# A change to a kernel

A Trainium2 kernel in raw Bass. Each change is traced through the code before it is run; then its result is given, and at the end why.

## The inputs

From the reference program:

~~~python
D_MODEL = 1024
BATCH = 1
SEQ = 256
DEPTH = 1
CHUNK = 64
D_MIX = D_MODEL
ATTN_HEADS = 8
ATTN_KV_HEADS = 2
HEAD_DIM = 64
ATTN_GROUP = ATTN_HEADS // ATTN_KV_HEADS
WINDOW = 128
WIN_CHUNKS = WINDOW // CHUNK
BAND = (WIN_CHUNKS + 1) * CHUNK
D_ATTN = ATTN_HEADS * HEAD_DIM
D_KV = ATTN_KV_HEADS * HEAD_DIM
POOL_WINDOWS = (2, 4, 8, 16)
POOL_GROUPS = len(POOL_WINDOWS)
D_POOL = D_MIX - D_ATTN
POOL_GROUP_DIM = D_POOL // POOL_GROUPS
D_IN = D_ATTN + 2 * D_KV + D_POOL
REL_BUCKETS = 32
REL_MAX_DIST = 128
PEER_KEYS = 128
PEER_EXPERTS = PEER_KEYS * PEER_KEYS
PEER_HEADS = 8
PEER_TOPK = 16
PEER_QDIM = 256
PEER_HALF = PEER_QDIM // 2
PEER_TOKEN_BLOCK = 128
EPS = 1e-6
NEG_INF = -1e30
N_HEADS = 8
HEAD_DIM_2 = D_MODEL // N_HEADS
ATTN_WIDTH = N_HEADS * HEAD_DIM_2
ROT_DIM = HEAD_DIM_2 // 4
ROPE_THETA = 500000.0
MOBA_BLOCK = 256
MOBA_TOPK = 3
Q_CHUNK = 32
LRU_WIDTH = D_MODEL
LRU_BLOCKS = 4
LRU_BLOCK_WIDTH = LRU_WIDTH // LRU_BLOCKS
CONV_WIDTH = 4
LRU_C = 8.0
def setup_inputs(seed=0):
    out = dict(first_inputs(seed))
    for name, value in second_inputs(seed + 1).items():
        if name != "x":
            out[name + "_2"] = value
    return out
def setup_inputs(seed=0):
    import zlib
    import numpy as np
    out = dict(_drawn_inputs(seed))
    spreads = {}
    factors = {'norm1_g': 3.441,
     'q_norm_g': 8.0,
     'k_norm_g': 8.0,
     'attn_sinks': 8.0,
     'pool_scale': 11.863,
     'norm2_g': 56.696,
     'b_rg_a_2': 64.0,
     'b_rg_i_2': 64.0,
     'rel_bias': 3.382,
     'attn_pre_norm_2': 6.232,
     'attn_post_norm_2': 32.027,
     'conv_b_2': 43.223,
     'mlp_pre_norm_2': 28.8,
     'mlp_post_norm_2': 33.855}
    for name, (base, spread) in spreads.items():
        noise = np.random.default_rng([zlib.crc32(name.encode()), seed]).standard_normal(out[name].shape)
        drawn = base * np.exp(spread * noise) if base else spread * noise
        out[name] = jnp.asarray(drawn.astype(out[name].dtype))
    for name, factor in factors.items():
        out[name] = (out[name] * factor).astype(out[name].dtype)
    return out
~~~

## The kernel

This version passes the check below. Parts that the changes do not touch are left out, as marked.

~~~python
import itertools
import math
from contextlib import ExitStack
import numpy as np
import concourse.bass as bass
from concourse import mybir
F32 = mybir.dt.float32
F32R = mybir.dt.float32r
U32 = mybir.dt.uint32
ALU = mybir.AluOpType
ACT = mybir.ActivationFunctionType
AX = mybir.AxisListType.X
P = 128
SEQ = 256
NT = SEQ // P
D = 1024
NC_ = D // P
EPS = 1e-6
NEG = -1e30
FLT_LOW = -3.0e38
HEADS = 8
KV = 2
HD = 64
# ... lines 24 to 28 left out
PH = 8
TOPK = 16
NKEYS = 128
SLOTS = NT * TOPK
TOPK_STAGES = 16
ROT = 32
HD2 = 128
RING = 4
SPLIT = 4
AHEAD = 3
QUERIES_FIRST = 2
LAST = 6
SLOTS_PER_QUERY = 8
LATE_FROM = 20
RESIDUAL_AT = 99
FIRST_QUERY_SLOTS = (12, 16)
GRING = 8
# ... lines 46 to 57 stand in the diff
def turn_of(n):
    return n if n < HELD[0] else n - len(HELD)
def bc(ap, axis, n):
    a = ap.unsqueeze(axis)
    shape = list(a.shape)
    shape[axis] = n
    return a.broadcast_to(shape)
def topk_at(h, t):
    return (2 * h + t if h < 2 else h + 2) * TOPK_STAGES
def gates_at(h, t):
    return 2 * h + t + 1 if h < 2 else h + 3
def xn_at(k, t, half=1):
    return 1 + 2 * t + half if k == 1 else 5 if t == 0 else 6 + half
# ... lines 71 to 77 left out
def p_at(b, t, hh=0):
    return 4 + t if b else 1 if t == 0 else 2 + hh
HALVES = [slice(0, 512), slice(512, 1024)]
# ... lines 81 to 85 left out
def build(nc, A, out):
    ctx = ExitStack()
    with ctx:
        def sb(name, shape, dt=F32):
            return ctx.enter_context(nc.sbuf_tensor(name, shape, dt))
# ... lines 91 to 93 left out
        def banks(b, n=1):
            return ps[:, b:b + n, :].rearrange("p b n -> p (b n)")
        ring = sb("ring", [P, RING, 1024])
        held = sb("held", [P, len(HELD), 1024])
# ... lines 98 to 103 stand in the diff
            pass
        sb("arena_lower", [P, 8192])
        late_hl = sb("late_hl", [P, 2, 2, NC_, P], F32R)
        yT = sb("yT", [P, 2, NC_, SEQ], F32R)
        with nc.sbuf_tensor("arena2", [P, 6144], F32) as arena2:
# ... lines 109 to 111 left out
        bias = sb("bias", [P, HEADS, SEQ])
        causal = sb("causal", [P, SEQ])
        prob = sb("prob", [P, 3072])
        row_gain = sb("row_gain", [P, D])
        ident = sb("ident", [P, P])
# ... lines 117 to 129 left out
        rinv = sb("rinv", [P, NT])
        acts = sb("acts", [P, 2 * SLOTS])
        gel = sb("gel", [P, 2 * SLOTS])
# ... lines 133 to 136 left out
        def view(buf, at, *dims):
            n = math.prod(dims)
            names = " ".join(f"d{i}" for i in range(len(dims)))
            return buf[:, at:at + n].rearrange(
                f"p ({names}) -> p {names}", **{f"d{i}": v for i, v in enumerate(dims)})
# ... lines 142 to 159 left out
        q_rows = [view(arena, 3072, SEQ), view(prob, 2560, SEQ)]
        q0T = [view(arena, 3328, 2, P), qpT[:, 0, :, P:SEQ]]
        onehot = view(arena, 12288, REL_N)[0:32]
        projT = view(arena, 0, 48, SEQ)
        rg_w = view(arena, 12288, 4, 1024)
# ... lines 165 to 170 stand in the diff
        rope_cos = bias[0:ROT, 0, :]
        rope_sin = bias[0:ROT, 1, :]
        swapped = [projT[0:ROT, 16:24, :], prob[0:ROT, 0:2048].rearrange("p (h s) -> p h s", h=8)]
        a_buf = projT[:, 16:24, :]
        a_sq = view(arena, 12288, 8, SEQ)
# ... lines 176 to 189 left out
        diag = view(prob, 0, GRING, P)
        eq = view(prob, 1024, 4, TOPK, TOPK)
        vals = sb("vals", [P, NT, 2, TOPK])
        ixu = sb("ixu", [P, 4, TOPK], U32)
        ixf = sb("ixf", [P, 4, TOPK])
        best = sb("best", [P, NT, TOPK])
        posu = sb("posu", [P, NT, TOPK], U32)
        poshl = sb("poshl", [P, NT, 2, TOPK], U32)
# ... lines 198 to 209 stand in the diff
        cols_ld, sinks_ld, pool_ld, row_ld, cst_ld, subk_ld = map(
            sem, ("cols_ld", "sinks_ld", "pool_ld", "row_ld", "cst_ld", "subk_ld"))
        rel_st, bias_ld, out_st = map(sem, ("rel_st", "bias_ld", "out_st"))
        w_ready = [sem(f"w_ready{i}") for i in range(RING)]
        held_ld = [sem(f"held_ld{i}") for i in range(len(HELD))]
        w_used, w_hi, w_lo, rgw_ld = map(sem, ("w_used", "w_hi", "w_lo", "rgw_ld"))
# ... lines 216 to 218 left out
        sq_done, root_done, inv_done = map(sem, ("sq_done", "root_done", "inv_done"))
        new_mean_step = sem("new_mean_step")
        part_sq, gained_done, first_half_done = map(sem, ("part_sq", "gained_done", "first_half_done"))
        xn_done, tr_done, xT_act, xT_dve = map(sem, ("xn_done", "tr_done", "xT_act", "xT_dve"))
# ... lines 223 to 225 left out
        rg_done, proj_evac, gated_evac = map(sem, ("rg_done", "proj_evac", "gated_evac"))
# ... lines 227 to 229 left out
        q0_mm, q0_rows, q0_turned, q0_evac = map(sem, ("q0_mm", "q0_rows", "q0_turned", "q0_evac"))
        sc0_done, sc0_evac, half_sq = map(sem, ("sc0_done", "sc0_evac", "half_sq"))
# ... lines 232 to 237 left out
        sc_done, sc_evac = sem("sc_done"), sem("sc_evac")
        tk, half_decoded, first_index = sem("tk"), sem("half_decoded"), sem("first_index")
        ex_done, gates_done = sem("ex_done"), sem("gates_done")
        uv_ready = [sem(f"uv_ready{i}") for i in range(GRING)]
        v_apart = [sem(f"v_apart{i}") for i in range(APART)]
        dots_done, gel_done, w_done, diag_made, v_used = map(
# ... lines 244 to 249 stand in the diff
        conv_step, a_done, th_done, lru_step, sqrt_done, hl_done, hid_sq = map(
            sem, ("conv_step", "a_done", "th_done", "lru_step", "sqrt_done", "hl_done", "hid_sq"))
        hl_hi, hl_lo, hid_hi = sem("hl_hi"), sem("hl_lo"), sem("hid_hi")
        gt_step, merged_done, sums_done = sem("gt_step"), sem("merged_done"), sem("sums_done")
        post_step, hid_done = map(sem, ("post_step", "hid_done"))
# ... lines 255 to 261 left out
        def small(k, t):
            at = 448 + 16 * k + 8 * t
# ... lines 264 to 281 left out
        def raw(n):
            at = held[:, n - HELD[0], :] if n in HELD else ring[:, turn_of(n) % RING, :]
            return at.rearrange("p (c n) -> p c n", n=P)
        def up_main(m):
            return banks(m % 4)[:, 0:SEQ]
        def up_rest(m):
# ... lines 288 to 293 stand in the diff
        def uv_slot(n):
            return uv_ring[:, uv_at[n % GRING], :]
        def hold(eng, s, value):
# ... lines 297 to 301 left out
        def _(sp_):
            sp_.dma_start(x[:, 0, 0:512], A["x"][:, 0, 0:512]).then_inc(x_half, 16)
            sp_.dma_start(x[:, 0, 512:D], A["x"][:, 0, 512:D]).then_inc(x_ld[0], 16)
            sp_.dma_start(ring[:, 0, :], A["weights"][0]).then_inc(w_ready[0], 16)
            sp_.dma_start(x[:, 1, :], A["x"][:, 1, :]).then_inc(x_ld[1], 16)
# ... lines 307 to 314 stand in the diff
            for n in range(RING, HELD[0]):
                next_weight(n)
                if n == W_PQ + 5:
                    for k, m in enumerate(HELD):
                        sp_.dma_start(held[:, k, :], A["weights"][m]).then_inc(held_ld[k], 16)
                if n == 10:
                    sp_.dma_start(pool_w[:], A["pool_w"]).then_inc(pool_ld, 16)
                    sp_.dma_start(band[:], A["band"]).then_inc(pool_ld, 16)
                if n == 12:
# ... lines 324 to 329 stand in the diff
                    n = W_X2 + s
                    sp_.wait_ge(w_lo, j * RING + (n - RING + 1))
                    at = turn_of(n) % RING
                    sp_.dma_start(ring[:, at, :], A["weights"][j * RING + n]).then_inc(w_ready[at], 16)
        @block.gpsimd
        def _(pool):
            pool.memset(ident[:], 0.0).then_inc(const_ready, 1)
# ... lines 337 to 346 left out
            def split_lo(n, i=None, step=8):
                if i is None:
                    pool.wait_ge(w_hi, n + 1)
                else:
                    hold(pool, w_hi, i * step + (n + 1))
                pair = split_pair(n)
                pool.tensor_tensor(pair[:, 1], raw(n), pair[:, 0].bitcast(F32), ALU.subtract).then_inc(w_lo, 1)
            pool.wait_ge(w_lo, FIRST_LO_DVE)
            for n in range(FIRST_LO_DVE, W_PQ + QUERIES_FIRST):
                split_lo(n)
            def gather(h, c):
                n = h * SLOTS + c
                if n >= GRING:
# ... lines 360 to 371 stand in the diff
                        pool.wait_ge(band_mm, 2)
                    if h == 0 and c == 0:
                        pool.wait_ge(first_index, 2)
                    elif h < 2 and (c == TOPK or c == (h == 0)):
                        pool.wait_ge(half_decoded, 9 * (2 * h + c // TOPK + 1))
                    elif h < 2 and c % (TOPK // 2) == 0:
                        pool.wait_ge(tk, topk_at(h, c // TOPK) + TOPK_STAGES)
                    elif c == 0:
                        pool.wait_ge(tk, topk_at(h, 0) + TOPK_STAGES)
                    if h == 0 and c == 2:
                        pool.wait_ge(pv_done, 4)
                    if h == 0 and c == 4:
                        pool.wait_ge(w_used, W_OUT + 2)
# ... lines 385 to 394 stand in the diff
                split_lo(n)
            with pool.Fori(0, (W_MLP - W_X2) // 8 - 1) as i:
                for n in range(W_X2 + 8, W_X2 + 16):
                    split_lo(n, i)
            with pool.Fori(0, (W_END - W_MLP) // 16) as i:
# ... lines 400 to 402 left out
        def _(act):
            act.dma_start(cols[:], A["cols"]).then_inc(cols_ld, 16)
            act.dma_start(onehot[:], A["onehot"]).then_inc(cst_ld, 16)
            act.dma_start(rel_sb[:], A["rel_bias"]).then_inc(cst_ld, 16)
            def square_sum(t, src):
                act.activation(xn[:, t, :], src, ACT.Square, accum_out=ssq[:, t:t + 1]).then_inc(sq_done, 1)
# ... lines 409 to 416 left out
            def square_root(r, t):
# ... lines 418 to 425 left out
                act.activation(root[:, t:t + 1], ssq[:, t:t + 1], ACT.Sqrt, bias=eps,
                               scale=1.0 / D).then_inc(root_done, 1)
            def first_half_square(r, t, src):
                act.activation(xn[:, t, 0:512], src, ACT.Square, accum_out=part_ssq[:, t:t + 1]).then_inc(part_sq, 1)
                act.wait_ge(part_sq, part_at(r, t) + 1)
                act.activation(part_eps[:, t:t + 1], part_ssq[:, t:t + 1], ACT.Identity,
                               bias=mlp_eps[:, t:t + 1] if r == 4 else eps_col[:],
                               scale=1.0 / D).then_inc(part_sq, 1)
            def second_half_square(t, src):
                act.activation(xn[:, t, 512:D], src, ACT.Square, accum_out=ssq[:, t:t + 1]).then_inc(sq_done, 1)
            def split_hi(n, i=None, step=8):
                def at(value, scale):
                    return value if i is None else i * scale + value
                if n in HELD:
                    act.wait_ge(held_ld[n - HELD[0]], 16)
                else:
                    act.wait_ge(w_ready[turn_of(n) % RING], at(16 * (turn_of(n) // RING + 1), step // RING * 16))
                if n >= SPLIT and n not in OWN_HOME:
                    act.wait_ge(w_used, at(PRIOR.get(n, n - SPLIT) + 1, step))
                act.activation(split_pair(n)[:, 0], raw(n), ACT.Identity).then_inc(w_hi, 1)
            def evac_xT(k, t, gain, chunks=range(NC_)):
                n = group_of(k, t)
                for c in chunks:
                    if c % n == 0:
                        act.wait_ge(tr_done, turned_at(k, t, c + n - 1))
                    i = act.activation(xT[:, 0, c, t * P:(t + 1) * P], turned_chunk(k, t, c), ACT.Identity,
                                       scale=1.0 if gain is None else cols[:, gain + c:gain + c + 1])
# ... lines 453 to 547 left out
            def pooled_out(t):
                act.wait_ge(band_mm, t + 1)
                for g in range(4):
                    act.activation(yT[:, 0, 4 + g, t * P:(t + 1) * P], banks(1 if t else 6)[:, g * P:(g + 1) * P], ACT.Identity,
                                   scale=cols[:, C_PS + g:C_PS + g + 1]).then_inc(pool_evac, 1)
# ... lines 553 to 565 left out
            def mix_first_square(t):
                act.wait_ge(mix_added, 2 * t + 1)
                act.activation(xn[:, t, 0:512], x[:, t, 0:512], ACT.Square,
                               accum_out=half_ssq[:, t:t + 1]).then_inc(half_sq, 1)
                act.wait_ge(half_sq, 2 * t + 1)
                act.activation(half_eps[:, t:t + 1], half_ssq[:, t:t + 1], ACT.Identity, bias=eps_col[:],
                               scale=1.0 / D).then_inc(half_sq, 1)
            def mix_second_square(t):
                act.wait_ge(mix_added, 2 * t + 2)
                act.activation(xn[:, t, 512:D], x[:, t, 512:D], ACT.Square,
                               accum_out=ssq[:, t:t + 1]).then_inc(sq_done, 1)
# ... lines 577 to 581 left out
            def query(m):
                act.wait_ge(w_used, W_PQ + m + 1)
                act.activation(qpT[:, m // 2 % 2, m % 2, :], banks((F_PQ + m) % 2)[:, 0:SEQ],
                               ACT.Identity).then_inc(proj_evac, 1)
            def first_queries(t):
                if t == 0:
                    act.wait_ge(q0_mm, 1)
                else:
                    act.wait_ge(w_used, W_PQ + 2)
# ... lines 591 to 595 left out
            def first_scores(t):
                act.wait_ge(sc0_done, t + 1)
                act.copy(sc_head0[:, t * SEQ:(t + 1) * SEQ], banks(6 * t)[:, SEQ:2 * SEQ]).then_inc(sc0_evac, 1)
            def scores_out(hh):
                act.wait_ge(sc_done, hh)
                act.activation(sc_all[:, hh, :], banks(6 + hh % 2), ACT.Identity).then_inc(sc_evac, 1)
            def gate_exps(h, tiles=range(NT)):
                act.wait_ge(tk, topk_at(h, tiles[0]) + 9)
                act.wait_ge(inv_done, norm_at(1, tiles[-1]) + 1)
# ... lines 605 to 612 stand in the diff
                    act.activation(xn[:, 0, :], banks(2, 2), ACT.Square, accum_out=ssq[:, 0:1]).then_inc(sq_done, 1)
                else:
                    act.wait_ge(first_half_done, 1)
                    first_half_square(2, 1, banks(4))
                    act.wait_ge(v_used, PH * SLOTS)
                    second_half_square(1, banks(5))
            def weights(n, count, turn):
                act.wait_ge(dots_done, n + count)
                act.activation(gel[:, turn_cols(n, count)], acts[:, turn_cols(n, count)], ACT.Gelu).then_inc(gel_done, 1)
                if n >= PH * SLOTS - LAST:
                    return
                h, c = divmod(n, SLOTS)
# ... lines 625 to 638 stand in the diff
                    weights(n, 2, n // 2 + 1)
                    return
                weights(n, 1, 0)
                if n == PH * SLOTS - 4:
# ... lines 643 to 671 left out
            for h in range(PH):
                for p in range(SLOTS // 2):
# ... lines 674 to 689 left out
                    late, step = divmod(h * SLOTS + 2 * p - LATE_FROM, SLOTS_PER_QUERY)
                    m = QUERIES_FIRST + 2 + late
                    if late >= 0 and step == 0 and m < 2 * PH - AHEAD:
                        split_hi(W_PQ + m + AHEAD)
                    if late > 0 and step == 2 and m <= 2 * PH and m % 2 == 0:
# ... lines 695 to 702 stand in the diff
                        act.dma_start(rope_sin, A["rope_sin"]).then_inc(cst_ld, 16)
                    if h == PH - 1 and p == 10:
                        x2_square(0)
# ... lines 706 to 715 left out
            for m in range(8):
                split_hi(W_X2 + m + AHEAD)
                act.wait_ge(w_used, W_X2 + m + 1)
                act.activation(xc[:, m, :], banks((F_X2 + m) % 2)[:, 0:SEQ], ACT.Identity,
                               scale=cols[:, C_CW + 24 + m:C_CW + 25 + m],
                               bias=cols[:, C_CB + m:C_CB + m + 1]).then_inc(proj_evac, 1)
# ... lines 722 to 725 left out
            def swap_rows(n):
                act.wait_ge(proj_evac, F_QK2 + 8 * n + 8)
# ... lines 728 to 857 left out
        def _(dve):
# ... lines 859 to 874 left out
            def split_lo(pair, c, src):
                return dve.tensor_tensor(pair[:, 1, c, :], src, pair[:, 0, c, :].bitcast(F32), ALU.subtract)
# ... lines 877 to 1059 left out
            def topk_stage(h, stage, tiles=(0, 1), ks=slice(0, TOPK)):
                lanes = [(2 * t + half, t, half) for t in tiles for half in range(2)]
                rs = slice(2 * tiles[0], 2 * tiles[-1] + 2)
                ts = slice(tiles[0], tiles[-1] + 1)
# ... lines 1064 to 1071 left out
                else:
                    dve.wait_ge(tk, topk_at(h, tiles[0]) + stage)
# ... lines 1074 to 1092 left out
                elif stage == 6:
                    for t in tiles:
                        i = dve.max(best[:, t, 0:8], cand[:, t, :])
                elif stage == 7:
                    for t in tiles:
# ... lines 1098 to 1104 stand in the diff
                        i = dve.max(best[:, t, 8:16], cand2[:, t, :])
                elif stage == 9:
                    for t in tiles:
                        i = dve.max_index(posu[:, t, 8:16], best[:, t, 8:16], cand2[:, t, :])
                else:
                    i = decode(h, stage - 10, tiles, ks)
                i.then_inc(tk, 1)
            half = TOPK // 2
            NEXT_STEPS = (range(0, 3), range(3, 6), range(6, 10), range(10, 13))
            def first_eight(h, t):
                small = cand2[:, t, 0:half * half]
                pair, top = slice(2 * t, 2 * t + 2), slice(0, half)
                def step(k, i):
# ... lines 1118 to 1121 left out
                dve.wait_ge(tk, topk_at(h, t) + 2)
                if h == 0 and t == 0:
                    dve.tensor_copy(posf[:, 0, :, 0:1], ixu[:, 0:2, 0:1]).then_inc(first_index, 1)
                    dve.wait_ge(first_index, 1)
                    dve.scalar_tensor_tensor(out=idx_all[:, 0, 0:1], in0=posf[:, 0, 0, 0:1], scalar=float(NKEYS),
                                             in1=posf[:, 0, 1, 0:1], op0=ALU.mult, op1=ALU.add).then_inc(first_index, 1)
# ... lines 1128 to 1143 left out
            def next_eight(h, t, steps):
                for k in steps:
                    if k < 4:
                        topk_stage(h, k + 2, (t,))
# ... lines 1148 to 1154 stand in the diff
                        topk_stage(h, k + 3, (t,), slice(half, TOPK))
            def make_gates(h, tiles=(0, 1)):
# ... lines 1157 to 1168 stand in the diff
                    first_eight(0, 1)
                elif h == 0 and 5 <= p < 9:
                    next_eight(0, 1, NEXT_STEPS[p - 5])
# ... lines 1172 to 1179 left out
                elif h == 1 and 1 <= p < 5:
                    next_eight(1, 1, NEXT_STEPS[p - 1])
                elif h == 1 and 5 <= p < 12:
                    for stage in range((0, 2, 4, 6, 8, 10, 13)[p - 5], (2, 4, 6, 8, 10, 13, 16)[p - 5]):
# ... lines 1184 to 1199 stand in the diff
                if last < 0:
                    expert_dot(h, c)
                    expert_dot(h, c + 1)
# ... lines 1203 to 1207 left out
                    expert_dot(h, c + 1)
                    last_diagonal(h, c + 1, last + 1)
            def last_diagonal(h, c, last):
# ... lines 1211 to 1217 stand in the diff
            first_eight(0, 0)
            next_eight(0, 0, range(0, 2))
            pooled_lo(1)
# ... lines 1221 to 1223 left out
            dve.wait_ge(xn_done, xn_at(1, 0))
# ... lines 1225 to 1234 left out
            for h in range(PH):
                for p in range(SLOTS // 2):
                    if h == 0 and p < 3:
                        continue
                    expert_pair(h, p)
                    if h == 0 and p == 5:
                        rstd(1, 1)
                        normalised(1, with_gain=True)
                    if h == 0 and p == 7:
                        make_gates(0, (1,))
                    if h == 0 and p == 15:
# ... lines 1246 to 1251 stand in the diff
                        keep_sums(0)
                    if h == PH - 1 and p == 15:
# ... lines 1254 to 1261 stand in the diff
            keep_sums(1)
            for m in range(8):
                for back in (1, 2, 3):
                    if back == 1:
                        dve.wait_ge(proj_evac, F_X2 + m + 1)
                    else:
                        dve.wait_ge(conv_step, 3 * m + back - 1)
                    dve.scalar_tensor_tensor(out=xc[:, m, back:], in0=banks((F_X2 + m) % 2)[:, 0:SEQ - back],
                                             scalar=cols[:, C_CW + 8 * (3 - back) + m:C_CW + 8 * (3 - back) + m + 1],
                                             in1=xc[:, m, back:], op0=ALU.mult, op1=ALU.add).then_inc(conv_step, 1)
            dve.wait_ge(cst_ld, 64)
            for n in range(2):
                rows = projT[0:ROT, 8 * n:8 * n + 8, :]
                dve.wait_ge(swap_ld[n], 32)
                dve.tensor_tensor(swapped[n], swapped[n], bc(rope_sin, 1, 8), ALU.mult).then_inc(rope_step, 1)
                dve.tensor_tensor(rows, rows, bc(rope_cos, 1, 8), ALU.mult).then_inc(rope_step, 1)
                dve.wait_ge(rope_step, 2 * n + 2)
                dve.tensor_tensor(rows, rows, swapped[n], ALU.add).then_inc(rope_done, 1)
            dve.wait_ge(rope_done, 2)
            def g_out(m):
                dve.wait_ge(w_used, W_G2 + m + 1)
# ... lines 1283 to 1375 left out
        def _(pe):
# ... lines 1377 to 1390 left out
            def weight(n, turn=None):
                pe.wait_ge(w_lo, n + 1 if turn is None else turn * 8 + (n + 1))
                return split_pair(n)
            def matmul3(dst, lhs, rhs, start, stop):
                pe.matmul(dst, lhs[0], rhs[0], start=start, stop=False)
                pe.matmul(dst, lhs[0], rhs[1], start=False, stop=False)
                return pe.matmul(dst, lhs[1], rhs[0], start=False, stop=stop)
            def parts(pair, *where):
                return [pair[(slice(None), k) + where] for k in range(2)]
# ... lines 1400 to 1540 left out
            GROUPS = [(0, 0, 0), (0, 0, 1), (1, 0, 0), (1, 0, 1), (1, 1, 0), (1, 1, 1)]
# ... lines 1542 to 1628 left out
            def key_scores(m):
                hh, p = m // 2, m % 2
                pe.wait_ge(proj_evac, F_PQ + m + 1)
                if hh == 2 and p == 0:
                    pe.wait_ge(sc0_evac, 2)
                if hh >= 3 and p == 0:
                    pe.wait_ge(sc_evac, hh - 2)
# ... lines 1636 to 1640 left out
            def expert(n):
                h, c = divmod(n, SLOTS)
                t = c // TOPK
                if n < PH * SLOTS - LAST:
                    pe.wait_ge(diag_made, n + 1)
                else:
                    pe.wait_ge(last_diag, n - (PH * SLOTS - LAST) + 1)
                if n >= PH * SLOTS - APART:
                    pe.wait_ge(v_apart[n - (PH * SLOTS - APART)], 16)
                for half in range(2):
                    j = pe.matmul(banks(2 + 2 * t + half), diag[:, n % GRING, :],
                                  uv_slot(n)[:, D + half * 512:D + (half + 1) * 512],
                                  start=(h == 0 and c % TOPK == 0), stop=(h == PH - 1 and c % TOPK == TOPK - 1))
# ... lines 1654 to 1659 stand in the diff
            expert(1)
            expert(2)
            expert(3)
# ... lines 1663 to 1667 left out
            for n in range(6, PH * SLOTS):
# ... lines 1669 to 1676 left out
                late, step = divmod(n - LATE_FROM, SLOTS_PER_QUERY)
                m = QUERIES_FIRST + 2 + late
                if late >= 0 and step == 1 and m <= 2 * PH:
                    if late:
# ... lines 1681 to 1686 stand in the diff
            keep_busy(4, 6)
            pe.wait_ge(x2_done, 1)
            transposes(2, 1)
# ... lines 1690 to 1699 left out
            for kind in range(2):
                for m in range(8):
# ... lines 1702 to 1704 left out
                    pe.wait_ge(proj_evac, f - 1)
                    for ic in range(2):
                        at = (g % 2 * 4 + ic * 2 + jc) * P
# ... lines 1708 to 1737 left out
            for n, b in enumerate((2, 3, 6, 7)):
                for h in (2 * n, 2 * n + 1):
                    for t in range(NT):
                        at = h % 2 * SEQ + t * P
# ... lines 1742 to 1798 left out
def kernel(**inputs):
# ... lines 1800 to 1809 left out
    stream = [
        w_in[:, 0:512].reshape(4, 2, P, 512).transpose(0, 2, 1, 3).reshape(4, P, 1024),
        w_in[:, 512:768].reshape(2, 4, P, 256).transpose(0, 2, 1, 3).reshape(2, P, 1024),
        feature_tiles(w_in[:, 768:1280]),
# ... lines 1814 to 1819 stand in the diff
        w2[:, 2048:3072].reshape(8, P, D),
        feature_tiles(w2[:, 5120:7168]),
        feature_tiles(g["w_branch_attn_2"][0]),
# ... lines 1823 to 1836 left out
    at, to = np.arange(SEQ)[:, None], np.arange(SEQ)[None]
# ... lines 1838 to 1871 left out
~~~

## The check

Each version is built for the chip and then run in the instruction-level simulator with its race detector on. The run must end, and the outputs must be finite and agree with the reference within bounds. A version can fail by a data race, a semaphore race, a deadlock, NaN or inf, wrong values, a read of memory that it has not written, or a refusal by the build. The simulator fills memory that was never written with NaN and refuses most reads of bytes that still belong to an earlier tile.

## Change 1, to the kernel above

~~~diff
--- before.py
+++ after.py
@@ -46,12 +46,27 @@
 APART = 2
 FIRST_LO_DVE = 2
 W_Q, W_KV, W_P, W_OUT, W_PQ = 0, 4, 6, 10, 18
-W_X2, W_QK2, W_G2, W_V2, W_GATES = 34, 42, 58, 66, 74
+W_DU, W_DV = 34, 42
+W_X2, W_QK2, W_G2, W_V2, W_GATES = 50, 58, 74, 82, 90
 SPLIT_LATE = W_PQ + QUERIES_FIRST + 2
 PRIOR = {13: 5, 14: 6, 15: 7, 16: 4, 17: 9, 18: 8, 19: 9, 20: 12, 21: 13, 22: 14, 23: 15, 24: 16}
-OWN_HOME = (8, 9, 10, 11, 12, 114, 115)
-W_BA, W_BL, W_OUT2, W_MLP, W_END = 90, 98, 106, 114, 178
-HELD = range(W_X2 - 4, W_X2)
+W_BA, W_BL, W_OUT2, W_MLP, W_END = 106, 114, 122, 130, 194
+OWN_HOME = (8, 9, 10, 11, 12, W_MLP, W_MLP + 1)
+HELD = range(W_DU - 4, W_DU)
+DENSE_ROWS = 8
+SPARSE_ROWS = NKEYS - DENSE_ROWS
+SPARSE = SPARSE_ROWS * NKEYS
+ODOT_FROM = 12
+BOTH_FROM = 66
+TOPK_FROM = {3: 64, 4: 80, 5: 96, 6: 112, 7: 128}
+DU_HI, DU_LO, DU_AT = ([a + 6 * c for c in range(8)] for a in (108, 119, 122))
+DENSE_EXPS = {0: 108, 1: 120, 2: 132, 3: 144, 4: 154, 5: 164, 6: 174, 7: 184}
+DENSE_GELU = 176
+DENSE_TURN = 196
+DV_AT = [204 + 4 * r for r in range(8)]
+DV_HI = [146 + 8 * r for r in range(4)] + [206 + 4 * r for r in range(4)]
+DV_LO = [a + 11 for a in DV_HI]
+DENSE_BANKS = (0, 1, 6, 7)
 F_P, F_PQ, F_X2, F_QK2, F_RG, F_G2, F_GATES = 0, 2, 18, 26, 42, 58, 66
 F_BA, F_BL, F_UP = 82, 90, 98
 C_N1, C_PS, C_AP, C_CW, C_CB, C_BA, C_BI, C_LAM, C_MP, C_QG, C_N2, C_END = 0, 8, 12, 20, 52, 60, 68, 76, 84, 92, 94, 102
@@ -98,6 +113,8 @@
         x = sb("x", [P, NT, D])
         xn = sb("xn", [P, NT, D])
         w_hl = sb("w_hl", [P, SPLIT, 2, NC_, P], F32R)
+        with nc.sbuf_tensor("dense_gates", [P, NT, 1024], F32) as dense_gates:
+            pass
         extra_hl = sb("extra_hl", [P, 2, NC_, P], F32R)
         xT = sb("xT", [P, 2, NC_, SEQ], F32R)
         with nc.sbuf_tensor("arena", [P, 16384], F32) as arena:
@@ -165,6 +182,8 @@
         v2 = xn
         sc_all = view(arena2, 0, PH, 4 * NKEYS)
         subk = view(arena2, 4096, 2 * PH, NKEYS)
+        spare_row = view(arena2, 4096, 1024)
+        late_gates = view(arena2, 5120, 4, SLOTS)
         xc = view(arena2, 0, 8, SEQ)
         Rg = view(arena2, 2048, 8, SEQ)
         Ig = view(arena2, 4096, 8, SEQ)
@@ -198,12 +217,13 @@
         posf = sb("posf", [P, NT, 2, TOPK])
         dec = sb("dec", [P, NT, 2, TOPK])
         idx_all = sb("idx_all", [P, PH, SLOTS], U32)
-        nbest = sb("nbest", [P, NT])
+        nbest = sb("nbest", [P, PH, NT])
+        least = sb("least", [P, PH, NT])
         ex = sb("ex", [P, 2, NT, TOPK])
-        exs = sb("exs", [P, 2, NT])
-        exr = sb("exr", [P, 2, NT])
+        exs = sb("exs", [P, PH, NT])
+        exr = sb("exr", [P, PH, NT])
         gates = sb("gates", [P, 2, SLOTS])
-        wts = sb("wts", [P, 2 * SLOTS])
+        wts = sb("wts", [P, SLOTS])
         rel_dram = nc.dram_tensor("rel_scratch", (HEADS, REL_N), F32).ap()
         x_ld = [sem(f"x_ld{t}") for t in range(NT)]
         x_half, qk_eps_done = sem("x_half"), sem("qk_eps_done")
@@ -244,6 +264,10 @@
             sem, ("dots_done", "gel_done", "w_done", "diag_made", "v_used"))
         x2_done = sem("x2_done")
         last_diag = sem("last_diag")
+        dense_sum, dense_exp, dense_kept, dense_added = map(
+            sem, ("dense_sum", "dense_exp", "dense_kept", "dense_added"))
+        dense_gelu, dense_w, dense_turned, dense_hi, dense_lo = map(
+            sem, ("dense_gelu", "dense_w", "dense_turned", "dense_hi", "dense_lo"))
         v2_act, v2_dve = sem("v2_act"), sem("v2_dve")
         swap_ld = [sem(f"swap_ld{n}") for n in range(2)]
         rope_step, rope_done, g_evac = map(sem, ("rope_step", "rope_done", "g_evac"))
@@ -288,6 +312,14 @@
             return banks(m % 4)[:, SEQ:2 * SEQ]
         def scores_of(h):
             return sc_all[:, h, :] if h else sc_head0
+        def gates_of(h):
+            return gates[:, h % 2, :] if h < 4 else late_gates[:, h - 4, :]
+        def key_sums(j):
+            return held[:, j % 2, :].rearrange("p (r n) -> p r n", n=NKEYS)
+        def key_exps(j):
+            return held[:, 2 + j % 2, :]
+        def dense_bank(t, half):
+            return banks(DENSE_BANKS[2 * t + half])
         def turn_cols(n, count):
             at = n % (2 * SLOTS)
             return slice(at, at + count)
@@ -307,8 +339,9 @@
             for n in range(1, RING):
                 sp_.dma_start(ring[:, n, :], A["weights"][n]).then_inc(w_ready[n], 16)
             def next_weight(n):
+                at = turn_of(n) % RING
                 sp_.wait_ge(w_lo, n - RING + 1)
-                sp_.dma_start(ring[:, n % RING, :], A["weights"][n]).then_inc(w_ready[n % RING], 16)
+                sp_.dma_start(ring[:, at, :], A["weights"][n]).then_inc(w_ready[at], 16)
             sp_.dma_start(sinks[:], A["sinks"].broadcast_to([P, HEADS])).then_inc(sinks_ld, 16)
             sp_.wait_ge(rel_cp, 1)
             sp_.dma_start(rel_dram, rel_tab[0:HEADS, :]).then_inc(rel_st, 16)
@@ -324,6 +357,8 @@
                     sp_.dma_start(row_gain[:], A["norm2_g"].broadcast_to([P, D])).then_inc(row_ld, 16)
                 if n == 14:
                     sp_.dma_start(subk[:], A["subkeys"]).then_inc(subk_ld, 16)
+            for n in range(W_DU, W_X2):
+                next_weight(n)
             sp_.wait_ge(v_apart[APART - 1], 16)
             with sp_.Fori(0, (W_END - W_X2) // RING) as j:
                 for s in range(RING):
@@ -360,12 +395,41 @@
                     pool.wait_ge(v_used, n - GRING + 1)
                 if n >= PH * SLOTS - APART:
                     pool.indirect_dma_start(uv_slot(n)[:, 0:D], None, A["peer_u"],
+                                            bass.IndirectOffsetOnAxis(idx_all[:, h, c:c + 1], 0),
+                                            bounds_check=SPARSE - 1, oob_is_err=False)\
+                        .then_inc(uv_ready[n % GRING], 16)
+                    return
+                if n < GRING:
+                    pool.indirect_dma_start(uv_slot(n), None, A["peer_uv"],
                                             bass.IndirectOffsetOnAxis(idx_all[:, h, c:c + 1], 0))\
                         .then_inc(uv_ready[n % GRING], 16)
                     return
                 pool.indirect_dma_start(uv_slot(n), None, A["peer_uv"],
-                                        bass.IndirectOffsetOnAxis(idx_all[:, h, c:c + 1], 0))\
+                                        bass.IndirectOffsetOnAxis(idx_all[:, h, c:c + 1], 0),
+                                        bounds_check=SPARSE - 1, oob_is_err=False)\
                     .then_inc(uv_ready[n % GRING], 16)
+            def dense_key_sums(j):
+                h, t = divmod(j, NT)
+                if h == 0:
+                    pool.wait_ge(sc0_evac, t + 1)
+                else:
+                    pool.wait_ge(sc_evac, h)
+                if j == 0:
+                    pool.wait_ge(w_lo, W_DU)
+                if j >= 2:
+                    pool.wait_ge(dense_kept, j - 1)
+                lanes = scores_of(h).rearrange("p (r n) -> p r n", r=4)
+                pool.tensor_tensor(key_sums(j), bc(lanes[:, 2 * t + 1, :], 1, DENSE_ROWS),
+                                   bc(lanes[:, 2 * t, SPARSE_ROWS:], 2, NKEYS), ALU.add).then_inc(dense_sum, 1)
+            def dense_turn(n):
+                for h, at in DENSE_EXPS.items():
+                    if n in (at + 6, at + 7):
+                        dense_key_sums(2 * h + n - at - 6)
+                if n in DU_LO:
+                    pool.wait_ge(w_lo, W_DU)
+                    split_lo(W_DU + DU_LO.index(n))
+                if n in DV_LO:
+                    split_lo(W_DV + DV_LO.index(n))
             for h in range(PH):
                 for c in range(SLOTS):
                     if h == 0 and c == 0:
@@ -385,10 +449,12 @@
                     if h == 0 and c == 6:
                         pool.wait_ge(w_used, W_OUT + 8)
                     gather(h, c)
+                    dense_turn(h * SLOTS + c)
             for k in range(APART):
                 c = SLOTS - APART + k
                 pool.indirect_dma_start(uv_slot(PH * SLOTS - APART + k)[:, D:2 * D], None, A["peer_v"],
-                                        bass.IndirectOffsetOnAxis(idx_all[:, PH - 1, c:c + 1], 0))\
+                                        bass.IndirectOffsetOnAxis(idx_all[:, PH - 1, c:c + 1], 0),
+                                        bounds_check=SPARSE - 1, oob_is_err=False)\
                     .then_inc(v_apart[k], 16)
             pool.wait_ge(w_lo, W_X2)
             for n in range(W_X2, W_X2 + 8):
@@ -605,8 +671,43 @@
                 if h >= 2:
                     act.wait_ge(gates_done, gates_at(h - 2, 1))
                 for t in tiles:
-                    act.activation(ex[:, h % 2, t, :], best[:, t, :], ACT.Exp, bias=nbest[:, t:t + 1],
-                                   scale=rinv[:, t:t + 1], accum_out=exs[:, h % 2, t:t + 1]).then_inc(ex_done, 1)
+                    act.activation(ex[:, h % 2, t, :], best[:, t, :], ACT.Exp, bias=nbest[:, h, t:t + 1],
+                                   scale=rinv[:, t:t + 1], accum_out=exs[:, h, t:t + 1]).then_inc(ex_done, 1)
+            def dense_exps(h):
+                for t in range(NT):
+                    j = 2 * h + t
+                    act.wait_ge(dense_sum, j + 1)
+                    act.wait_ge(tk, topk_at(h, t) + 9)
+                    if j >= 2:
+                        act.wait_ge(dense_added, j - 1)
+                    act.activation(key_exps(j), key_sums(j).rearrange("p r n -> p (r n)"), ACT.Exp,
+                                   bias=nbest[:, h, t:t + 1], scale=rinv[:, t:t + 1]).then_inc(dense_exp, 1)
+            def dense_gelus():
+                act.wait_ge(w_used, W_DU + 8)
+                for t in range(NT):
+                    for half in range(2):
+                        act.activation(x[:, t, HALVES[half]], dense_bank(t, half), ACT.Gelu,
+                                       scale=rinv[:, t:t + 1]).then_inc(dense_gelu, 1)
+            def dense_highs(t):
+                for half in range(2):
+                    act.wait_ge(dense_turned, 2 * t + half + 1)
+                    act.activation(xT[:, 0, 4 * half:4 * half + 4, t * P:(t + 1) * P],
+                                   dense_bank(t, half).rearrange("p (c n) -> p c n", n=P),
+                                   ACT.Identity).then_inc(dense_hi, 1)
+            def dense_turn(n):
+                for c in range(8):
+                    if n == DU_HI[c]:
+                        split_hi(W_DU + c)
+                    if n == DV_HI[c]:
+                        split_hi(W_DV + c)
+                for h, at in DENSE_EXPS.items():
+                    if n == at:
+                        dense_exps(h)
+                if n == DENSE_GELU:
+                    dense_gelus()
+                for t in range(NT):
+                    if n == DENSE_TURN + 2 * t:
+                        dense_highs(t)
             def x2_square(t):
                 if t == 0:
                     act.wait_ge(v_used, PH * SLOTS - TOPK)
@@ -625,14 +726,14 @@
                 act.wait_ge(gates_done, gates_at(h, c // TOPK))
                 act.wait_ge(gel_done, turn)
                 for m in range(n, n + count):
-                    act.activation(wts[:, turn_cols(m, 1)], gel[:, turn_cols(m, 1)], ACT.Identity,
-                                   scale=gates[:, h % 2, m % SLOTS:m % SLOTS + 1]).then_inc(w_done, 1)
+                    act.activation(wts[:, m % SLOTS:m % SLOTS + 1], gel[:, turn_cols(m, 1)], ACT.Identity,
+                                   scale=gates_of(h)[:, m % SLOTS:m % SLOTS + 1]).then_inc(w_done, 1)
                 for m in range(n, n + count):
                     act.wait_ge(w_done, m + 1)
                     if m >= GRING:
                         act.wait_ge(v_used, m - GRING + 1)
                     act.activation(diag[:, m % GRING, :], ident[:], ACT.Identity,
-                                   scale=wts[:, turn_cols(m, 1)]).then_inc(diag_made, 1)
+                                   scale=wts[:, m % SLOTS:m % SLOTS + 1]).then_inc(diag_made, 1)
             def pair_weights(h, p):
                 n = h * SLOTS + 2 * p
                 if n < PH * SLOTS - LAST:
@@ -695,8 +796,12 @@
                         scores_out(m // 2 - 1)
                     if late >= 0 and step == SLOTS_PER_QUERY - 2 and m < 2 * PH:
                         query(m)
-                    if 0 < h < PH - 1 and p == 11:
-                        gate_exps(h + 1)
+                    if h == 1 and p == 11:
+                        gate_exps(2)
+                    for hh, at in TOPK_FROM.items():
+                        if h * SLOTS + 2 * p == at + 12:
+                            gate_exps(hh)
+                    dense_turn(h * SLOTS + 2 * p)
                     if h == PH - 1 and p == 0:
                         act.wait_ge(tk, topk_at(PH - 1, 0) + TOPK_STAGES)
                         act.dma_start(rope_cos, A["rope_cos"]).then_inc(cst_ld, 16)
@@ -1098,7 +1203,7 @@
                         dve.max_index(posu[:, t, 0:8], best[:, t, 0:8], cand[:, t, :])
                         dve.match_replace(cand2[:, t, :], best[:, t, 0:8], cand[:, t, :], FLT_LOW)
                     dve.wait_ge(inv_done, norm_at(1, tiles[-1]) + 1)
-                    i = dve.scalar_tensor_tensor(out=nbest[:, ts], in0=best[:, ts, 0], scalar=-1.0, in1=rinv[:, ts],
+                    i = dve.scalar_tensor_tensor(out=nbest[:, h, ts], in0=best[:, ts, 0], scalar=-1.0, in1=rinv[:, ts],
                                                  op0=ALU.mult, op1=ALU.mult)
                 elif stage == 8:
                     for t in tiles:
@@ -1148,7 +1253,7 @@
                     elif k == 4:
                         dve.wait_ge(tk, topk_at(h, t) + 6)
                         dve.wait_ge(inv_done, norm_at(1, t) + 1)
-                        dve.scalar_tensor_tensor(out=nbest[:, t:t + 1], in0=best[:, t, 0:1], scalar=-1.0,
+                        dve.scalar_tensor_tensor(out=nbest[:, h, t:t + 1], in0=best[:, t, 0:1], scalar=-1.0,
                                                  in1=rinv[:, t:t + 1], op0=ALU.mult, op1=ALU.mult).then_inc(tk, 1)
                         dve.match_replace(cand2[:, t, :], best[:, t, 0:half], cand[:, t, :], FLT_LOW).then_inc(tk, 1)
                     else:
@@ -1157,12 +1262,50 @@
                 ts = slice(tiles[0], tiles[-1] + 1)
                 n = gates_at(h, tiles[-1])
                 dve.wait_ge(ex_done, h * NT + tiles[-1] + 1)
-                dve.reciprocal(exr[:, h % 2, ts], exs[:, h % 2, ts]).then_inc(gt_step, 1)
-                dve.wait_ge(gt_step, n)
-                if h >= 2:
+                dve.reciprocal(exr[:, h, ts], exs[:, h, ts]).then_inc(gt_step, 1)
+                dve.tensor_copy(least[:, h, ts], best[:, ts, TOPK - 1])
+                dve.scalar_tensor_tensor(out=ex[:, h % 2, ts], in0=dec[:, ts, 0, :], scalar=float(SPARSE_ROWS),
+                                         in1=ex[:, h % 2, ts], op0=ALU.is_lt, op1=ALU.mult).then_inc(gt_step, 1)
+                dve.wait_ge(gt_step, 2 * n)
+                if h in (2, 3):
                     dve.wait_ge(w_done, (h - 1) * SLOTS)
-                dve.tensor_tensor(gates[:, h % 2, :].rearrange("p (t k) -> p t k", t=NT)[:, ts], ex[:, h % 2, ts],
-                                  bc(exr[:, h % 2, ts], 2, TOPK), ALU.mult).then_inc(gates_done, 1)
+                dve.tensor_tensor(gates_of(h).rearrange("p (t k) -> p t k", t=NT)[:, ts], ex[:, h % 2, ts],
+                                  bc(exr[:, h, ts], 2, TOPK), ALU.mult).then_inc(gates_done, 1)
+            def dense_add(j):
+                h, t = divmod(j, NT)
+                kept = key_exps(j)
+                dve.wait_ge(dense_exp, j + 1)
+                dve.scalar_tensor_tensor(out=kept, in0=key_sums(j).rearrange("p r n -> p (r n)"),
+                                         scalar=least[:, h, t:t + 1], in1=kept,
+                                         op0=ALU.is_ge, op1=ALU.mult).then_inc(dense_kept, 1)
+                dve.wait_ge(dense_kept, j + 1)
+                if h == 0:
+                    dve.wait_ge(w_used, W_PQ + QUERIES_FIRST + 1)
+                    dve.tensor_scalar(dense_gates[:, t, :], kept, exr[:, h, t:t + 1], None,
+                                      ALU.mult).then_inc(dense_added, 1)
+                    return
+                dve.wait_ge(dense_added, j - 1)
+                dve.scalar_tensor_tensor(out=dense_gates[:, t, :], in0=kept, scalar=exr[:, h, t:t + 1],
+                                         in1=dense_gates[:, t, :], op0=ALU.mult, op1=ALU.add).then_inc(dense_added, 1)
+            def dense_weights(t):
+                dve.wait_ge(dense_gelu, 2 * t + 2)
+                dve.wait_ge(dense_added, 2 * PH - 1 + t)
+                dve.tensor_tensor(x[:, t, :], x[:, t, :], dense_gates[:, t, :], ALU.mult).then_inc(dense_w, 1)
+            def dense_lows(t):
+                for half in range(2):
+                    dve.wait_ge(dense_hi, 2 * t + half + 1)
+                    split = (slice(4 * half, 4 * half + 4), slice(t * P, (t + 1) * P))
+                    dve.tensor_tensor(xT[(slice(None), 1) + split], dense_bank(t, half).rearrange("p (c n) -> p c n", n=P),
+                                      xT[(slice(None), 0) + split].bitcast(F32), ALU.subtract).then_inc(dense_lo, 1)
+            def dense_turn(n):
+                for h, at in DENSE_EXPS.items():
+                    if n in (at + 2, at + 4):
+                        dense_add(2 * h + (n - at - 2) // 2)
+                for t in range(NT):
+                    if n == DENSE_TURN - 6 + 2 * t:
+                        dense_weights(t)
+                    if n == DENSE_TURN + 2 + 2 * t:
+                        dense_lows(t)
             def topk_steps(h, p):
                 if h == 0 and p == 4:
                     weight_lo(W_PQ + QUERIES_FIRST)
@@ -1184,16 +1327,24 @@
                         topk_stage(2, stage)
             def late_query(h, p):
                 late, step = divmod(h * SLOTS + 2 * p - LATE_FROM + 2, SLOTS_PER_QUERY)
-                if step == 0 and 0 <= late < W_X2 - SPLIT_LATE:
+                if step == 0 and 0 <= late < W_DU - SPLIT_LATE:
                     weight_lo(SPLIT_LATE + late)
             def expert_dot(h, c):
                 n = h * SLOTS + c
                 u = uv_slot(n)[:, 0:D]
                 dve.wait_ge(uv_ready[n % GRING], 16 * (n // GRING + 1))
-                dve.tensor_tensor_reduce(u, u, xn[:, c // TOPK, :], 1.0, 0.0, ALU.mult, ALU.add,
+                out = u
+                if n >= ODOT_FROM:
+                    out = row_gain[:] if n < BOTH_FROM or n % 2 == 0 else spare_row
+                    if n == ODOT_FROM:
+                        dve.wait_ge(xn_done, xn_at(1, 1))
+                    elif n > ODOT_FROM:
+                        dve.wait_ge(dots_done, n if n <= BOTH_FROM else n - 1)
+                dve.tensor_tensor_reduce(out, u, xn[:, c // TOPK, :], 1.0, 0.0, ALU.mult, ALU.add,
                                          acts[:, turn_cols(n, 1)]).then_inc(dots_done, 1)
-                if 1 < h < PH - 1 and c < TOPK_STAGES:
-                    topk_stage(h + 1, c)
+                for hh, at in TOPK_FROM.items():
+                    if at <= n < at + TOPK_STAGES:
+                        topk_stage(hh, n - at)
             def expert_pair(h, p):
                 c = 2 * p
                 last = h * SLOTS + c - (PH * SLOTS - LAST)
@@ -1211,7 +1362,7 @@
                 n = h * SLOTS + c
                 dve.wait_ge(gel_done, (PH * SLOTS - LAST) // 2 + last + 1)
                 dve.wait_ge(v_used, n - GRING + 1)
-                dve.tensor_scalar(diag[:, n % GRING, :], ident[:], gates[:, h % 2, c:c + 1], gel[:, turn_cols(n, 1)],
+                dve.tensor_scalar(diag[:, n % GRING, :], ident[:], gates_of(h)[:, c:c + 1], gel[:, turn_cols(n, 1)],
                                   ALU.mult, ALU.mult).then_inc(last_diag, 1)
             def keep_sums(t):
                 dve.tensor_copy(x[:, t, :], banks(2 + 2 * t, 2)).then_inc(x2_done, 1)
@@ -1246,6 +1397,10 @@
                         make_gates(1, (0,))
                     if h == 1 and p == 6:
                         make_gates(1, (1,))
+                    for hh, at in TOPK_FROM.items():
+                        if h * SLOTS + 2 * p == at + TOPK_STAGES:
+                            make_gates(hh)
+                    dense_turn(h * SLOTS + 2 * p)
                     if h == PH - 1 and p == 11:
                         rstd(2, 0)
                         normalised(0, banks(2, 2))
@@ -1254,8 +1409,8 @@
                         evac_xT(2, 0, C_AP)
                     if h == 4 and p == 12:
                         softplus()
-                if 0 < h < PH - 1:
-                    make_gates(h + 1)
+                if h == 1:
+                    make_gates(2)
             rstd(2, 1)
             normalised_halves(1, banks(4, 2))
             evac_xT(2, 1, C_AP)
@@ -1654,6 +1809,41 @@
                     if n == PH * SLOTS - 1 and half == 0:
                         j.then_inc(first_half_done, 1)
                 j.then_inc(v_used, 1)
+            def dense_scores(c):
+                w = weight(W_DU + c)
+                if c == 0:
+                    pe.wait_ge(proj_evac, F_PQ + 2 * PH)
+                    pe.wait_ge(sc_evac, PH - 1)
+                for t in range(NT):
+                    for half in range(2):
+                        i = matmul3(dense_bank(t, half).rearrange("p (c n) -> p c n", n=P),
+                                    parts(xT, c, slice(t * P, (t + 1) * P)), parts(w, slice(4 * half, 4 * half + 4)),
+                                    c == 0, c == NC_ - 1)
+                i.then_inc(w_used, 1)
+            def dense_transposes(t):
+                pe.wait_ge(dense_w, t + 1)
+                for r in range(DENSE_ROWS):
+                    i = pe.transpose(dense_bank(t, r // 4)[:, r % 4 * P:(r % 4 + 1) * P],
+                                     x[:, t, r * P:(r + 1) * P], ident[:])
+                    if r % 4 == 3:
+                        i.then_inc(dense_turned, 1)
+            def dense_values(r):
+                w = weight(W_DV + r)
+                for t in range(NT):
+                    pe.wait_ge(dense_lo, 2 * t + r // 4 + 1)
+                    for half in range(2):
+                        i = matmul3(banks(2 + 2 * t + half).rearrange("p (c n) -> p c n", n=P),
+                                    parts(xT, r, slice(t * P, (t + 1) * P)), parts(w, slice(4 * half, 4 * half + 4)),
+                                    False, False)
+                i.then_inc(w_used, 1)
+            def dense_turn(n):
+                if n in DU_AT:
+                    dense_scores(DU_AT.index(n))
+                for t in range(NT):
+                    if n == DENSE_TURN + 2 * t:
+                        dense_transposes(t)
+                if n in DV_AT:
+                    dense_values(DV_AT.index(n))
             expert(0)
             pe.wait_ge(sc0_evac, 1)
             transposes(1, 1)
@@ -1681,6 +1871,7 @@
                         key_scores(m - 1)
                     if m < 2 * PH:
                         query_product(m)
+                dense_turn(n)
                 if n == PH * SLOTS - 7:
                     transposes(2, 0)
             pe.wait_ge(sc_evac, PH - 1)
@@ -1814,6 +2005,8 @@
         g["w_out"][0].reshape(8, P, D)[[4, 5, 6, 7, 0, 1, 2, 3]],
         g["peer_wq"][0][:, 0:256].reshape(2, 4, P, 256).transpose(0, 2, 1, 3).reshape(2, P, 1024),
         feature_tiles(g["peer_wq"][0][:, 256:]),
+        g["peer_u"][0][SPARSE:].T.reshape(8, P, DENSE_ROWS * NKEYS),
+        g["peer_v"][0][SPARSE:].reshape(DENSE_ROWS, P, D),
         feature_tiles(w2[:, 3072:4096]),
         feature_tiles(w2[:, 0:2048]),
         feature_tiles(w2[:, 4096:5120]),
~~~

### Trace

1. The hunks, in order.
- Constants: W_DU=34 and W_DV=42 (eight tiles each) enter the stream and W_X2 moves to 50. HELD stays 30..33 and OWN_HOME is recomputed. Turn tables DU_HI/LO/AT, DV_HI/LO/AT and DENSE_EXPS are added.
- Buffers: dense_gates (over w_hl's neighbourhood), spare_row and late_gates in arena2, nbest/least/exs/exr per head, wts halved.
- Semaphores: nine dense_* names.
- Helpers: gates_of, key_sums/key_exps in `held`, dense_bank over PSUM banks 0, 1, 6, 7.
- SP: `next_weight` uses turn_of and also runs for 34..49.
- Pool: bounded gathers, dense_key_sums, and split_lo of tiles 34..49 at listed turns.
- ACT: dense_exps, dense_gelus, dense_highs, split_hi at listed turns, and new gate_exps turns.
- DVE: masked gates, dense_add, dense_weights, dense_lows, dot outputs to row_gain/spare_row.
- PE: dense_scores, dense_transposes, dense_values.
- Host: the two new tile groups.

2. Does the stream renumbering hold? Tile 34 has turn 30, slot 2, the slot that W_X2 had before. W_X2=50 has turn 46, slot 2 as well. The SP loop runs (194-50)/4 = 36 trips, and (178-34)/4 was also 36. OWN_HOME becomes 130 and 131, again the first two MLP tiles. The numbering is consistent.

3. Does spare_row destroy subkeys in use? It covers arena2 4096..5119, which is subk 0..7. Odd dots from 67 write it. PE calls `key_scores(m - 1)` with m=8 at 20+32+1=53, so subk 7 is read by turn 53. Dot 67 waits for gather 67, which waits v_used 60, after turn 53 on PE. late_gates at 5120..5247 is subk 8, read at turn 61; head 4's gates are made at 96. Both are closed through v_used.

4. Does discarding dot products into row_gain hit its reader? `normalised(1, with_gain=True)` runs at p=5 (pair 10, 11), and dot 12 waits `xn_done, xn_at(1, 1)`. Later dots wait for dots_done before reusing the row. Closed.

5. Can a skipped out-of-range gather expose unwritten bytes? The first GRING=8 gathers are unbounded over peer_uv, so each slot is filled once before a bounded gather. Rows with first key 120 or above get zero gate by `is_lt` against 120. Stale slot contents are therefore multiplied by zero and are finite.

6. Now the tile pipeline. The tables are:
- DU_HI = 108, 114, 120, 126, 132, 138, 144, 150.
- DU_LO = 119, 125, ..., 155, 161.
- DU_AT = 122, ..., 158, 164.
- DV_HI = 146, 154, 162, 170, 206, ...
- DV_LO = 157, 165, 173, 181, 217, ...

First trip: ACT at 108 runs split_hi(34), needing w_used 31. Product 12 of W_PQ (tile 30) comes at PE turn 20+64+1=85. Pool at 119 waits w_hi 35; PE at 122 waits w_lo 35. All arrive in order. `pool.wait_ge(w_lo, W_DU)` makes Pool's increments follow DVE's last one.

7. Middle trip: tile 38 has hi at 132, which needs w_used 35 (PE 122). Lo is at 143 and the product at 146. Tile 42 on ACT at 146 needs w_used 39, which is PE's product at 146. Could that deadlock? PE first needs `diag_made` 147. The pair-weights call is in omitted lines, so its position cannot be quoted. dense_highs at ACT 196 likewise waits on PE's transposes at 196, so the design presumes that the pair's diagonals come earlier in the turn. No cycle is shown by the printed lines.

8. The join of the two groups: are the tiles split in tile order? The semaphores are plain counters, and every wait assumes that the count n+1 means tile n. ACT turn 144 splits tile 40 (w_hi 41). Turn 146 splits tile 42 (w_hi 42). Turn 150 splits tile 41 (w_hi 43). The order is 40, 42, 41. On Pool, turn 155 is tile 40's low part (w_lo 34+7=41), turn 157 is tile 42's low part (w_lo 42), and turn 161 is tile 41's low part (w_lo 43). So w_lo reaches 42 while tile 41's low part is not made.

9. Does Pool's own wait repair it? split_lo(42) waits w_hi 43, which includes the high split of 41, so tile 42's pair is safe and ACT's read of tile 41 is over. Nothing in that wait makes tile 41's low part earlier.

10. Who trusts w_lo 42? SP: `sp_.wait_ge(w_lo, n - RING + 1)` for n=45 is w_lo >= 42. Tile 45 has turn 41, slot 1. Its previous occupant has turn 37, which is tile 41. So once Pool finishes tile 42 at turn 157, SP may start the DMA of tile 45 into ring slot 1, while Pool's `split_lo(41)` at turn 161 still has to read `raw(41)` from that slot. split_lo(41) waits only for w_hi >= 42, already true. No semaphore joins the DMA's completion (w_ready[1]) to this Pool read, nor the read to the DMA's start.

11. Is the overlap only theoretical? Between turns 157 and 161 Pool must issue gathers 158..161, each waiting for v_used to advance. SP has nothing else to wait for: tile 44 needed w_lo 41, already met. The Trainium skill's DMA page gives a fixed cost near 2 µs, so the load likely lands before or during that stretch. The subtraction then yields tile 45 minus tile 41's high part, a large wrong value in the low half.

12. A second victim: PE's `weight(W_DU + 7)` at turn 164 waits w_lo >= 42, also satisfied by tile 42's increment rather than tile 41's. The pair's low half is then read with no semaphore tied to Pool's write. Gather 164 follows split_lo(41) in Pool's queue, which may hide the timing but is not a completion wait on that write. Later DV tiles from 43 onward (hi 154, lo 165) count correctly again, since `w_hi` stands at 43 after turn 150 and `w_lo` at 43 after turn 161.

13. Other places, briefly. The dense banks wait for proj_evac 18 and sc_evac 7 before the start. dense_gelus waits w_used 42 before reading the banks, and the transposes wait for dense_w. Held slots reused as key sums wait w_lo 34. These orders have lines.

14. Weighing: the misordered split of tiles 41 and 42 follows from the printed tables on every schedule. It leaves the ring-slot 1 DMA write for tile 45 and Pool's read of tile 41 unordered. The race detector should meet that first; with it off, wrong dense scores would follow. The forecast is a data race.

Verdict before the run: it fails with a data race (chance of passing: 5 in 100).

### Result

The version read memory that it had not written, or went out of bounds.

~~~text
RuntimeError: Attempt to read data for sbuf tensor dec (id: 53) accessed memory that's partially uninitialized
~~~

## Trying a fix

The message says that a read of `dec` touched elements never written; it names no tile or instruction. The change makes `make_gates` read all sixteen lanes of `dec[:, ts, 0, :]`. For head 0, tile 1, the call stands after pair 7, where `next_eight` has run only steps 6 to 9, stages 9 to 12. Stages 13 to 15 follow in pair 8, so the second eight are likely undecoded. Softmax alone needed only stage 9. Tile 0's call is left out and may be equally early. The gates must therefore wait until stage 15 is issued; deferring inside `make_gates` covers every call, and a wait on `tk` orders the read. Separately, the misordering of trace step 8 is real: tile 42 must be split after tile 41.

~~~diff
--- before.py
+++ after.py
@@ -65,5 +65,5 @@
 DENSE_TURN = 196
 DV_AT = [204 + 4 * r for r in range(8)]
-DV_HI = [146 + 8 * r for r in range(4)] + [206 + 4 * r for r in range(4)]
+DV_HI = [152, 154, 162, 170] + [206 + 4 * r for r in range(4)]
 DV_LO = [a + 11 for a in DV_HI]
 DENSE_BANKS = (0, 1, 6, 7)
@@ -1215,4 +1215,9 @@
                     i = decode(h, stage - 10, tiles, ks)
                 i.then_inc(tk, 1)
+                if stage == TOPK_STAGES - 1:
+                    decoded.update((h, t) for t in tiles)
+                    if (h, tuple(tiles)) in asked:
+                        make_gates(h, tiles)
+            decoded, asked = set(), set()
             half = TOPK // 2
             NEXT_STEPS = (range(0, 3), range(3, 6), range(6, 10), range(10, 13))
@@ -1260,4 +1265,8 @@
                         topk_stage(h, k + 3, (t,), slice(half, TOPK))
             def make_gates(h, tiles=(0, 1)):
+                if any((h, t) not in decoded for t in tiles):
+                    asked.add((h, tuple(tiles)))
+                    return
+                dve.wait_ge(tk, topk_at(h, tiles[-1]) + TOPK_STAGES)
                 ts = slice(tiles[0], tiles[-1] + 1)
                 n = gates_at(h, tiles[-1])
~~~

An early call is now emitted right after stage 15, so all lanes of `dec` exist; the order of calls and the `gt_step` counts stay. Tile 42's high and low splits move to turns 152 and 163, giving 41, 42, 43 in both counters before the products need them. The risk is a cycle if an omitted DVE line between the old call and stage 15 depends on the first gates, or a further fault in the never-reached dense path. Chance of passing: 60 in 100.

The patched version passed the check.

The pass confirms the deferred gates together with the new turns; no run tested the `DV_HI` hunk alone, and the patched version was not run on a chip. It cures the read and gives up early gates for head 0, tile 1. Two statements are wrong: by pair 7 `next_eight` has run steps 0 to 9, not "only steps 6 to 9", and "needed only stage 9" is one too late, since `topk_at(h, tiles[0]) + 9` counts stages 0 to 8. Tile 0's call was guessed at. The body of `decode` and the place where `expert_pair` calls `topk_steps` are left out, so that stages 13 to 15 write the missing lanes of `dec` is inferred from the stage order, the message and the pass.

## Why change 1 failed

The rule that decides is the check's own: most reads of unwritten bytes are refused, as this DVE read of `dec` was. A wait covers only what is ordered before the increments that it counts. `ex_done` promises only stages 0 to 8, and the decode stages start at stage 10.

The passing kernel kept the early call safe because `make_gates` used only `ex` and `exs`. By the code's order on the in-order DVE queue, a chip would test leftover contents of `dec` and could mask head 0 gates wrongly (not run).

The trace in hindsight. Step 5 went wrong. It leaned on "`is_lt` against 120" for the zero gate and never asked who writes `dec` before that read. Running `NEXT_STEPS` by hand against `if h == 0 and p == 7:` would have shown three stages still to come. Step 13's "These orders have lines" does not cover it either.

Steps 8 to 12 recount correctly on the order 40, 42, 41 and on `w_lo` 42 releasing slot 1 too early. That second fault is real in the printed lines, though no run showed it. The patched version lacks it: tile 42's high split at 152 comes after tile 41's at 150, and its low split at 163 after 161.

Step 14 ranked wrongly. The `dec` read comes at head 0, p = 7 at the latest, about turn 14; the weight tiles meet trouble near turn 157. "The race detector should meet that first" compared no turns.

To carry over. When a change gives a step scheduled by turn a new operand, list that operand's writers and check that the last one is ordered before the step; a wait placed for the old operands need not cover the new one.
